# A change to a kernel

A Trainium2 kernel in Tile. Each change is traced through the code before it is run; then its result is given, and at the end why.

## The inputs

From the reference program:

~~~python
D_MODEL = 1024
BATCH = 1
SEQ = 1024
DEPTH = 1
HEAD_DIM = 64
BRANCH_WIDTH = D_MODEL // 2
A_GROUPS = ((128, 1), (512, 4), (2048, 16))
A_HEADS = BRANCH_WIDTH // HEAD_DIM
B_HEADS = BRANCH_WIDTH // HEAD_DIM
B_KV_HEADS = B_HEADS // 4
M_HEADS = 4
M_HEAD_DIM = BRANCH_WIDTH // M_HEADS
N_MEM = 256
GRID_W = 64
ROPE_THETA = 10000.0
Q_BLOCK = 128
NORM_EPS = 1e-6
NEG_INF = -1e30
N_BRANCHES = 3
A_QKV = 3 * len(A_GROUPS) * A_HEADS * HEAD_DIM
B_Q = B_HEADS * HEAD_DIM
B_KV = B_KV_HEADS * HEAD_DIM
M_Q = M_HEADS * M_HEAD_DIM
SPLIT_SIZES = (A_QKV, B_Q, B_KV, B_KV, M_Q, BRANCH_WIDTH, BRANCH_WIDTH, BRANCH_WIDTH, N_BRANCHES * D_MODEL)
IN_WIDTH = A_QKV + B_Q + 2 * B_KV + M_Q + 3 * BRANCH_WIDTH + N_BRANCHES * D_MODEL
kernel_name = 'hybrid_dilated_axial_memory_block'
_drawn_inputs = setup_inputs
def setup_inputs(seed: int = 0) -> dict:
    key = jax.random.key(seed)
    ks = jax.random.split(key, 16)
    nrm = jax.random.normal
    f32 = jnp.float32
    return {
        'x': nrm(ks[0], (BATCH, SEQ, D_MODEL), f32),
        'mem': nrm(ks[1], (BATCH, N_MEM, D_MODEL), f32),
        'g_pre': 1.0 + 0.05 * nrm(ks[2], (DEPTH, D_MODEL), f32),
        'w_in': nrm(ks[3], (DEPTH, D_MODEL, IN_WIDTH), f32) * D_MODEL ** -0.5,
        'b_merge': 0.1 * nrm(ks[4], (DEPTH, N_BRANCHES * D_MODEL), f32),
        'q_norm': 1.0 + 0.05 * nrm(ks[5], (DEPTH, HEAD_DIM), f32),
        'k_norm': 1.0 + 0.05 * nrm(ks[6], (DEPTH, HEAD_DIM), f32),
        'g_mem': 1.0 + 0.05 * nrm(ks[7], (DEPTH, D_MODEL), f32),
        'w_mem_kv': nrm(ks[8], (DEPTH, D_MODEL, 2 * M_Q), f32) * D_MODEL ** -0.5,
        'w_br_a': nrm(ks[9], (DEPTH, BRANCH_WIDTH, D_MODEL), f32) * BRANCH_WIDTH ** -0.5,
        'w_br_b': nrm(ks[10], (DEPTH, BRANCH_WIDTH, D_MODEL), f32) * BRANCH_WIDTH ** -0.5,
        'w_br_m': nrm(ks[11], (DEPTH, BRANCH_WIDTH, D_MODEL), f32) * BRANCH_WIDTH ** -0.5,
        'w_out': nrm(ks[12], (DEPTH, D_MODEL, D_MODEL), f32) * D_MODEL ** -0.5,
        'g_post': 1.0 + 0.05 * nrm(ks[13], (DEPTH, D_MODEL), f32),
    }
def setup_inputs(seed=0):
    import zlib
    import numpy as np
    out = dict(_drawn_inputs(seed))
    spreads = {}
    factors = {'q_norm': 10.486, 'k_norm': 3.782, 'g_mem': 8.0, 'w_br_a': 5.11}
    for name, (base, spread) in spreads.items():
        noise = np.random.default_rng([zlib.crc32(name.encode()), seed]).standard_normal(out[name].shape)
        drawn = base * np.exp(spread * noise) if base else spread * noise
        out[name] = __import__('jax').numpy.asarray(drawn.astype(out[name].dtype))
    for name, factor in factors.items():
        out[name] = (out[name] * factor).astype(out[name].dtype)
    return out
~~~

## The kernel

This version passes the check below. Parts that the changes do not touch are left out, as marked.

~~~python
from contextlib import ExitStack
import numpy as np
import concourse.bass as bass
import concourse.tile as tile
from concourse import mybir
from concourse._compat import with_exitstack
F32 = mybir.dt.float32
R = mybir.dt.float32r
AF = mybir.ActivationFunctionType
OP = mybir.AluOpType
AX = mybir.AxisListType
D = 1024
S = 1024
NT = 8
P = 128
EPS = 1e-6
HD = 64
DIL = (1, 4, 16)
C_ID, C_GP, C_GM, C_BM, C_END = 0, 130, 138, 146, 426
B_COS, B_SIN, B_QN, B_QS, B_KN, B_KS = 0, 512, 170, 234, 298, 362
M_SCALE = 128 ** -0.5
def key_blocks(g):
    if g == 2:
        return [(c, 128) for c in range(0, S, 128)]
    L = S // DIL[g]
# ... lines 26 to 31 left out
def window(g, T):
    if g == 2:
        return T * 128, T * 128 + 128, 384
    L = S // DIL[g]
    c0 = (T * 128) // L * L
    lo = max(T * 128 - 64, c0)
    hi = min(T * 128 + 192, c0 + L)
    return lo, hi, lo - (T * 128 - 64) + 64
@with_exitstack
def block(ctx: ExitStack, tc: tile.TileContext, x, xT, memT, cst, msk, bcst, tabA, gpost,
          wu, wv, wb, wmem, wbr, wout, out):
    nc = tc.nc
    V, A, G, PE = nc.vector, nc.scalar, nc.gpsimd, nc.tensor
    const = ctx.enter_context(tc.tile_pool(name="const", bufs=1))
    hp = ctx.enter_context(tc.tile_pool(name="hp", bufs=16))
    wp = ctx.enter_context(tc.tile_pool(name="wp", bufs=2))
    ps = ctx.enter_context(tc.tile_pool(name="ps", bufs=1, space=bass.MemoryType.PSUM))
    dram = ctx.enter_context(tc.tile_pool(name="dram", bufs=1, space=bass.MemoryType.DRAM))
    def psd():
        return ps.tile([P, 512], F32, name="d", tag="d", bufs=2)
# ... lines 52 to 61 left out
    def pss1():
        return bank["p"].tile([P, 512], F32, name="s1", tag="s1", bufs=bank["n"][1])
    def pst():
        return bank["p"].tile([P, 4, 128], F32, name="tr", tag="t", bufs=bank["n"][2])
# ... lines 66 to 70 left out
    ident = cs[:, C_ID:C_ID + 128]
# ... lines 72 to 81 left out
    def split(dst_h, dst_l, src):
        A.activation(dst_h, src, AF.Copy)
        V.tensor_tensor(dst_l, src, dst_h.bitcast(F32), op=OP.subtract)
    extra = []
    def load_w(src, n=1024):
# ... lines 87 to 100 left out
    def rstd_of(dst, ssq, n, post=None):
# ... lines 102 to 129 left out
        for _ in range(count):
# ... lines 131 to 166 left out
    def add_filler(j):
        spilled.add(j)
        def evac(half, p):
# ... lines 170 to 172 left out
            nc.sync.dma_start(thd[j, :, half * 512:half * 512 + 512], th)
        add_unit(wu[U_M + j], evac)
    def add_gate(i, p_):
        def evac(half, p):
            th = fp["p"].tile([P, 512], F32, name="fth", bufs=2)
            V.tensor_tensor(th, p, rb[:, half * 512:half * 512 + 512], op=OP.mult)
            A.activation(p, th, AF.Tanh, scale=0.5)
            V.scalar_tensor_tensor(th, p, 1.0, th, op0=OP.add, op1=OP.mult)
            nc.sync.dma_start(g2d[i, p_, :, half * 512:half * 512 + 512], th)
        add_unit(wu[U_G + 4 * i + p_], evac)
    g2d = dram.tile([3, 4, P, S], F32, name="g2d")
# ... lines 184 to 190 stand in the diff
    vdr = dram.tile([3, 4, S, 128], F32, name="vdr")
    def pool(name, side="left"):
        p = tc.tile_pool(name=name, bufs=1, side=side, reuse_waits="tile")
        return p, p.__enter__()
    def close(p):
        p.__exit__(None, None, None)
    startp, st = pool("start")
    kvp, kvl = pool("kvl", "right")
    mlp, ml = pool("ml", "right")
    mbp, mb = pool("mb", "right")
    KS = kvl.tile([P, 2, S], R, name="KS")
# ... lines 202 to 207 left out
    acc = st.tile([P, S], F32, name="acc")
    def cols_of(col, acc, n):
        p = pst()
        for T in range(n):
# ... lines 212 to 215 left out
        for T in range(n):
# ... lines 217 to 230 left out
    def fetch_wb(c0):
        raws = []
# ... lines 233 to 235 left out
        return raws, mb.tile([P, 8, 256], R, name="wbh"), mb.tile([P, 8, 256], R, name="wbl")
    def load_wb(c0):
        raws, th, tl = fetch_wb(c0)
# ... lines 239 to 252 left out
    def qk_norm_rope(p, nh, T, Ct, St, post, dst):
# ... lines 254 to 262 left out
        pv = p[:, :w].rearrange("p (h d) -> p h d", h=nh)
# ... lines 264 to 277 left out
        V.tensor_reduce(ss, t2, axis=AX.X, op=OP.add)
        G.tensor_tensor(ss, ss, rsq[n][:, :, None].to_broadcast([P, 2, 2]), op=OP.mult)
        G.tensor_scalar(ss, ss, EPS, None, op0=OP.add)
# ... lines 281 to 286 left out
        V.tensor_tensor(t1, t1, t2, op=OP.add)
        return t1, ss
    late = []
    def kv_out(n, kn):
        tp = pst()
# ... lines 292 to 294 left out
        for kv in range(2):
            src = tp[kv * 64:kv * 64 + 64, 0:2, :].rearrange("p t q -> p (t q)")
# ... lines 297 to 301 left out
        banks = [pss1(), pss1(), pss1(), pso()]
# ... lines 303 to 316 left out
        G.tensor_tensor(rsq, rcol, rcol, op=OP.mult)
# ... lines 318 to 323 left out
        mh.append(st.tile([P, 4, 256], R, name=f"mh{c}", tag=f"xk{2 + c}"))
        mlo.append(st.tile([P, 4, 256], R, name=f"ml{c}", tag=f"xk{4 + c}"))
# ... lines 326 to 361 left out
        for T in range(NT):
# ... lines 363 to 383 left out
    for nm in ("Ck", "Sk", "Cq", "Sq"):
# ... lines 385 to 397 left out
    banks = kv_proj()
# ... lines 399 to 410 left out
        late.append(lambda n=n: kv_out(n, kns[n]))
# ... lines 412 to 417 left out
        mm.append(st.tile([P, 2], F32, name="col"))
# ... lines 419 to 422 left out
        mm.append(st.tile([P, 256], F32, name="mbc"))
# ... lines 424 to 430 left out
        V.tensor_tensor(wl, raw, wh.bitcast(F32), op=OP.subtract)
# ... lines 432 to 484 left out
        for _ in range(4):
            yield 250
        st = {}
# ... lines 488 to 566 left out
    half = [slice(0, 512), slice(512, 1024)]
    with tc.tile_pool(name="ba", bufs=1, reuse_waits="tile") as ba:
        fp["p"] = ba
        QQ = {}
        def q_prep(T):
            if T:
                QQ[T] = (ba.tile([P, 8, 128], R, name="QH", bufs=2), ba.tile([P, 8, 128], R, name="QL", bufs=2))
            QH, QL = [v.rearrange("p (j e) q -> p e j q", e=2) for v in QQ[T]]
# ... lines 575 to 603 left out
        def b_att():
            st = {}
            blocks = []
            def row_max(i, x):
# ... lines 608 to 611 left out
                QH, _ = QQ[T]
# ... lines 613 to 617 left out
            def shift(i):
                T, kv = divmod(i, 2)
                tp = pst()
# ... lines 621 to 623 left out
            def scores(i, kt):
                T, kv = divmod(i, 2)
                d = st[i]
                QH, QL = QQ[T]
# ... lines 628 to 638 left out
            def pv(i):
# ... lines 640 to 712 left out
        V.reciprocal(rl, rl)
        nc.sync.dma_start(rld.rearrange("h (a b) -> (h a) b", b=64), rl)
    close(qp)
    close(kvp)
    end_psum()
    phase_psum("ps_v", s1=6)
    v_first = ready.pop(len(queue))
    manual = tc.manual_schedule(engines={ET.Activation, ET.DVE, ET.Pool, ET.SP})
    manual.__enter__()
    lo, hi = half
# ... lines 723 to 730 stand in the diff
    def wslot(j):
        return wp.tile([P, 1024], R, name=("wh", "wl")[j])
# ... lines 733 to 744 stand in the diff
    vv = [vp.tile([P, 512], F32, name=f"vv{j}") for j in range(4)]
    vy = [vp.tile([P, 512], F32, name=f"vy{j}") for j in range(4)]
    SB, TB_ = {}, {}
    def parts_of(t):
        return t[:, lo], t[:, hi]
    def blocks_at(i, k):
# ... lines 751 to 753 left out
        if i == 3 and k < 2:
            SB[i, k], t = wslot(0), wslot(1)
# ... lines 756 to 782 left out
    def v_store(r, g, T, src, late_=False):
        A.activation(r, src, AF.Copy, scale=rcol[:, T:T + 1])
# ... lines 785 to 788 left out
        V.tensor_tensor(r, ps_, z, op=OP.add)
        return lambda: v_store(r, VG[1 + u], 4 * t + j, r, u + t > 0)
    def v_evac(i, j, ps_):
        nm = PRODUCTS[i][0]
# ... lines 793 to 800 left out
        dst = vy if nm == "S3" else vv
        V.tensor_tensor(dst[j], ps_, vv[j], op=OP.add)
# ... lines 803 to 807 left out
            OT[r] = [vp.tile([P, 512], F32, name=x) for x in ("vot", "vgt", "vrt")]
# ... lines 809 to 821 left out
            MO[k] = [tr.tile([P, S], F32, name=f"m{x}", tag=f"T1{2 * (k % 2) + j}") for j, x in enumerate("og")]
# ... lines 823 to 829 left out
    seq = [(p_, g) for p_ in range(4) for g in range(3)]
# ... lines 831 to 833 left out
    NQ, last = len(seq), len(pairs) - 1
    BL = {n: {} for n in range(len(pairs))}
    def load_pair(n, u):
        if u == 0 or n == 0:
            BL[n][u] = wp.tile([P, 1024], F32, name="wr", bufs=WR)
        else:
            BL[n][u] = sr.tile([P, 1024], F32, name="rw", bufs=2)
        nc.sync.dma_start(BL[n][u], wu[pairs[n][1][u]])
    def own_blocks(n):
        wh = wp.tile([P, 1024], R, name="wh")
        wl = wp.tile([P, 1024], R, name="wl")
# ... lines 845 to 851 stand in the diff
        u, v, op = {1: lambda: (part(n, 2), part(n, 3), OP.add), 2: lambda: (to[1], part(n, 0), OP.subtract),
                    3: lambda: (part(n, 0), part(n, 2), OP.subtract),
                    4: lambda: (part(n, 1), to[2], OP.subtract)}[j]()
        G.tensor_tensor(to[j], u, v, op=op)
    turn = [0]
    def v_banks():
        turn[0] ^= 1
        return [pss1() for _ in range(4)] if turn[0] else [pss1(), pss1(), psd(), psd()]
    FIRST = 16
    steps_v = [(None, e, k) for e in range(2) for k in range(8)] + [(i, 0, k) for i in range(7) for k in range(4)]
    left = []
    for n, (i, e, k) in enumerate(steps_v):
# ... lines 864 to 886 left out
        for nm, s0 in (("S1", 7), ("S3", 11), ("S2", 17), ("S4", 21)):
            if 0 <= n - s0 < 4:
                sum_at(nm, n - s0)
        for stage in (2, 1, 0):
            r, at = divmod(n - 6 - (0, 2, 3)[stage], 4)
            if at == 0 and 0 <= r < 8:
                operand(r, stage)
            r, at = divmod(n - 4 - (0, 2, 3)[stage], 6)
            if at == 0 and 0 <= r < 4:
                operand_m(r, stage)
        if n == FIRST + 10:
            for j in range(2):
                nc.sync.dma_start(tab[j], tabA[:, j])
        if n == FIRST + 17:
            V.tensor_tensor(tab[0], tab[0], rb, op=OP.mult)
            G.tensor_tensor(tab[1], tab[1], rb, op=OP.mult)
# ... lines 903 to 919 stand in the diff
                    left.append(lambda b=now[j], T=4 * e + j: [lambda: v_store(rs(), VG[0], T, b)])
                else:
                    left.append(lambda i=i, j=j, b=now[j]: v_evac(i, j, b))
# ... lines 923 to 925 left out
    close(vpp)
    srp, sr = pool("sr")
    rpp, rp = pool("rope", "right")
    def half_of(ap, half, g):
        if g == 0:
            return ap[:, half * 512:half * 512 + 512]
# ... lines 932 to 940 stand in the diff
          "B22": [(hh[k + 4][:, hi], hl[k + 4][:, hi]) for k in range(4)]}
    PRODUCT = {"1": ("A11", "B11"), "2": ("A12", "B21"), "3": ("S2", "T2"), "4": ("S1", "T1"),
# ... lines 943 to 960 stand in the diff
            banks_of[n, "abc"["142".index(x)]] = pss1()
        if x == "7" and n == last:
            banks_of[n, "d"] = psd()
        return banks_of[n, "b" if x in "46" else "c" if x == "2" else "d" if x == "7" and n == last else "a"]
    def prod(n, x):
        an, bn = PRODUCT[x]
        dst = bank_for(n, x)
        ah, al = [v.rearrange("p (k f) -> p k f", k=4) for v in BL[n][an]]
        terms = [t for k in range(4) for t in (
            (ah[:, k], TB[bn][k][0]), (ah[:, k], TB[bn][k][1]), (al[:, k], TB[bn][k][0]))]
# ... lines 971 to 974 left out
    def rs_():
        return sr.tile([P, 512], F32, name="rs", bufs=3)
    RT, QO = {}, {}
    def out_qk(n, u, t, x, z):
# ... lines 979 to 986 left out
        for dst, by in zip(RT[n, u], tab):
            dst, src, by = half_of(dst, t, g), x, by[:, half[t]]
            if g:
                dst = dst.rearrange("p r u -> p u r")
                src, by = [z.rearrange("p (u r) -> p u r", r=DIL[g]) for z in (src, by)]
# ... lines 992 to 1003 left out
    def rope_store(n, u):
        if (n, u) in QO:
            p_, g = pairs[n][2]
            nc.sync.dma_start(qkd[p_, g, u], QO.pop((n, u)))
    def out_gate(n, u, t, x, z):
        kind, _, who = pairs[n]
# ... lines 1010 to 1044 left out
    def qk_load(n):
        p_, g = seq[n]
        d = OPS[p_, g] = {}
        for u, nm in enumerate("qk"):
            d[nm] = aq.tile([P, S], F32, name=f"a{nm}", bufs=2)
            nc.sync.dma_start(d[nm], qkd[p_, g, u])
    def m_load(tile_):
        nc.sync.dma_start(tile_, od[2, len(MB)])
        MB.append(tile_)
    START = [(0, "1"), (0, "2"), (0, "4"), (0, "3"), (1, "1"), (0, "5"), (1, "4"), (0, "7"), (0, "6"), (1, "3"),
             (1, "2"), (1, "5")]
    order = list(START)
# ... lines 1057 to 1083 stand in the diff
            if x == "3":
                own_blocks(n + 1)
            j = {"4": 1, "3": 2, "2": 3, "5": 4}.get(x) if n > 1 else {"3": 1, "2": 2, "5": 3}.get(x)
            if j:
                weight_sum(n + 1, j, SF)
            if n == 1 and x == "5":
                weight_sum(2, 4, SF)
            if x == ("4" if n > 1 else "3") and n + 2 <= last:
                load_pair(n + 2, 0)
                load_pair(n + 2, 1)
# ... lines 1094 to 1110 left out
    accs, YR, YW, YT = [], {}, {}, {}
# ... lines 1112 to 1126 left out
    def y_units():
        for m, (i, f) in enumerate(Y_STEPS):
# ... lines 1129 to 1132 left out
            for e, h in enumerate(half):
                s = psd()
                terms = []
# ... lines 1136 to 1144 left out
                else:
                    V.scalar_tensor_tensor(th[:, h], th[:, h], 1.0, s, op0=OP.add, op1=OP.mult)
                    G.tensor_tensor(accs[f][:, h], accs[f][:, h], th[:, h], op=OP.add)
# ... lines 1148 to 1153 left out
    filled = [0]
    def fill(n):
        for _ in range(n):
            next(filler)
# ... lines 1158 to 1165 stand in the diff
        then = evac(*before) if before else []
        tasks(n, nm)
        for f in then:
            if f:
                f()
        before = n, nm
        if (n, nm) == (NQ + 1, "1"):
            close(rpp)
            aqp, aq = pool("aqk", "right")
            qk_load(0)
            mask = aq.tile([P, 512], F32, name="mask")
# ... lines 1177 to 1184 left out
            y_split(0)
    for f in evac(*before):
        f()
    close(srp)
# ... lines 1189 to 1207 stand in the diff
                v = vdr[g, p_]
                if g == 2:
                    vv = v.rearrange("(u r) f -> u r f", r=16)
                    for z in range(2):
                        nc.sync.dma_start(vfull[z * 64:z * 64 + 64].rearrange("p b h d -> p b (h d)"), vv[:, z::2])
                    return
                if g == 0:
                    nc.sync.dma_start(vfull[:, 0:7].rearrange("p b h d -> p b (h d)"),
                                      v[64:960].rearrange("(b q) f -> q b f", q=128))
                else:
                    nc.sync.dma_start(vfull[:, 0:4].rearrange("p b h d -> p b (h d)"),
                                      v.rearrange("(u r) f -> u r f", r=4)[64:192])
                for z in range(2):
                    zs, f = slice(z * 64, z * 64 + 64), slice(z * 64, z * 64 + 64)
                    if g == 0:
                        nc.sync.dma_start(vpart[zs, 0:2, z], v.rearrange("(b q) f -> q b f", q=64)[:, 0::15, f])
                    else:
# ... lines 1225 to 1230 stand in the diff
            def turned(T, h):
                lo, hi, _ = window(g, T)
                return hi - lo == 192 and (h == 0) == (blocks_of(T)[0][2] == 64)
# ... lines 1234 to 1247 stand in the diff
                        if turned(T, h):
                            c = lo + blocks_of(T)[0][2]
                            cuts = [(0, c, hi), (hi - c, lo, c)]
                        for o, a, c in cuts:
                            PE.matmul(raws[T][h][:, o:o + c - a], qa[hs, T * 128:T * 128 + 128], ka[hs, a:c],
# ... lines 1253 to 1275 stand in the diff
                pp = aa.tile([P, 4, 128], F32, name="app", bufs=6)
# ... lines 1277 to 1283 stand in the diff
                    for h in range(2):
                        add(h, h, f)
                        add(2, h, e)
                    k = 3
                else:
# ... lines 1289 to 1295 stand in the diff
                    V.tensor_copy(pp[:, :k], tp[:, :k])
                else:
                    A.activation(pp[:, :k], tp[:, :k], AF.Copy)
# ... lines 1299 to 1347 stand in the diff
            GG[1, k] = aa.tile([P, S], F32, name="ot", bufs=2)
            nc.sync.dma_start(GG[1, k], od[1, k])
        def b_split(k):
            split(hh[k + 4], hl[k + 4], GG.pop((1, k)))
        def a_load(k, both=True):
# ... lines 1353 to 1361 stand in the diff
        def combine(p_):
# ... lines 1363 to 1400 stand in the diff
                nc.sync.dma_start(od[0, p_], ogs[2])
            return dict(fetch=fetch, weights=weights, weights2=weights2, load=load, weigh=weigh, add=add, store=store,
                        ogs=ogs)
        items = [item(n, *x) for n, x in enumerate(seq)]
        NQS = 4 * len(items)
        def at(q):
            return (items[q // 4], q % 4) if 0 <= q < NQS else (None, 0)
# ... lines 1408 to 1417 stand in the diff
                if j == 1:
                    COM[p_] = combine(p_ - 1)
                    COM[p_]["fetch"]()
# ... lines 1421 to 1432 stand in the diff
                    c["store"]()
            if n == 0 and j or n == 1 and j == 0:
                b_load((j - 1) % 4)
            if n == 0 and j > 1 or n == 1 and j < 2:
                b_split((j - 2) % 4)
            for k, q in ((0, 33), (1, 37)):
                x = 4 * n + j - q
                if x == 0:
                    a_load(k)
                elif x == 2:
                    a_mult(k)
                elif x == 3:
                    a_split(k)
            if (n, j) == (9, 3):
                a_load(2, False)
            elif (n, j) == (11, 0):
                a_mult(2, COM[3]["ogs"][2])
            elif (n, j) == (11, 1):
# ... lines 1451 to 1514 stand in the diff
    close(trp)
    end_psum()
    phase_psum("ps_o", s2=3)
    mgp, mg = pool("mg")
    wo = [(hh[k + 4], hl[k + 4]) for k in range(4)]
    wo += [(mg.tile([P, D], R, name=f"woh{k}"), mg.tile([P, D], R, name=f"wol{k}")) for k in range(4, 8)]
    raws = {}
    def wo_load(k):
        raws[k] = mg.tile([P, D], F32, name="raw", bufs=3)
        nc.sync.dma_start(raws[k], wout[k])
    def out_operand():
        return wp.tile([P, 8, 128], R, name="wh"), wp.tile([P, 8, 128], R, name="wl")
    def out_split(ah, al, T, k):
        src = accs[k][:, T * 128:T * 128 + 128]
# ... lines 1529 to 1542 left out
    for T in range(NT):
# ... lines 1544 to 1547 left out
        sv = pss().rearrange("p a b -> p (a b)")
        cuts = [(0, 512), (512, 1024)] if T < NT - 1 else [(0, 512), (512, 768), (768, 1024)]
        terms = []
# ... lines 1551 to 1573 left out
        else:
            sq = fo.tile([P, 512], F32, name="fsq", bufs=1)
            for h, (a, b) in enumerate(cuts):
                A.activation(sq[:, :b - a], parts[h], AF.Square, accum_out=ss[:, h:h + 1])
# ... lines 1578 to 1582 left out
            G.tensor_tensor(ss[:, 3:4], ss[:, 3:4], mhalf[:, 0:1], op=OP.pow)
            for h, (a, b) in enumerate(cuts):
                c = slice(a, b)
                V.scalar_tensor_tensor(res[:, c], res[:, c], ss[:, 3:4], xt[:, c], op0=OP.mult, op1=OP.add)
# ... lines 1587 to 1593 stand in the diff
KV_K = 5
WR, KV_STEP, RB_WAIT, KN_PAD = 2, 700, 1500, 2800.0
LAG_S, LAG_T, LAG_P, LAG_F = 10, 12, 14, 15
# ... lines 1597 to 1608 left out
def layout(inp):
# ... lines 1610 to 1654 left out
    def angles(pos, dr):
        half = dr // 2
# ... lines 1657 to 1666 left out
    cr, sr = angles(t // 64, 32)
# ... lines 1668 to 1682 left out
def kernel(**inputs):
# ... lines 1684 to 1689 left out
    for n in _ORDER:
        a = np.ascontiguousarray(arr[n])
        arrays[f"in_{n}"] = a
        args.append(nc.dram_tensor(f"in_{n}", a.shape, mybir.dt.from_np(a.dtype), kind="ExternalInput").ap())
    args.append(nc.dram_tensor("out_0", (S, D), F32, kind="ExternalOutput").ap())
# ... lines 1695 to 1698 left out
~~~

## The check

Each version is built for the chip and then run in the instruction-level simulator with its race detector on. The run must end, and the outputs must be finite and agree with the reference within bounds. A version can fail by a data race, a semaphore race, a deadlock, NaN or inf, wrong values, a read of memory that it has not written, or a refusal by the build. The simulator fills memory that was never written with NaN and refuses most reads of bytes that still belong to an earlier tile. Tile gives a tile its slot at its first write; tiles of one tag take their slots in the order in which the code first writes them, while other ready work may be reordered; a deadlock over slots is found when the kernel is built. The race detector takes semaphore waits and drains, with what follows from them, as order. Queue order serves between TensorE's matmuls and transposes, except in the row-tile case below; on another engine it does not order a compute instruction's write after an earlier compute instruction's read, whatever the distance. It also counts as data races, when nothing orders them, two engines on one PSUM bank and 32-partition quadrant, reads included; two matmuls from different row tiles of one tiling mode into one bank and quadrant; and two Pool instructions in which different Q7 cores both read or both write the same 16 partitions, the cores being counted from each operand's start partition. A wait on an engine's compute instruction covers its earlier compute instructions. Most reads of SBUF or PSUM bytes last written under another tensor's name are refused, padding included.

## Change 1, to the kernel above

~~~diff
--- before.py
+++ after.py
@@ -184,7 +184,7 @@
     od = dram.tile([3, 4, P, S], F32, name="od")
     lbd = dram.tile([8, S], F32, name="lbd")
     rld = dram.tile([8, S], F32, name="rld")
-    std = dram.tile([4, 2, 3, 2, S], F32, name="std")
+    std = dram.tile([4, 3, 4 * S], F32, name="std")
     wgd = dram.tile([4, 2, 3, S], F32, name="wgd")
     qkd = dram.tile([4, 3, 2, P, S], F32, name="qkd")
     tsd = dram.tile([4, 4, P, 512], F32, name="tsd")
@@ -723,8 +723,9 @@
     tbp, tb = pool("tb")
     tab = [tb.tile([P, S], F32, name=f"tab{j}") for j in range(2)]
     vpp, vp = pool("vp")
+    t23p, t23 = pool("t23", "right")
     trp, tr = pool("tr", "right")
-    T1 = []
+    T1, T2, T3 = [], [], []
     PRODUCTS = (("A11", "B11"), ("A12", "B21"), ("S2", "T2"), ("S3", "T3"), ("S4", "B22"), ("S1", "T1"), ("A22", "T4"))
     def slot():
         return vp.tile([P, 1024], R, name="sl", bufs=8)
@@ -733,12 +734,13 @@
     slots0 = [slot() for _ in range(4)]
     def rs():
         return vp.tile([P, 512], F32, name="vr", bufs=5)
-    raw1 = vp.tile([P, 4, 512], F32, name="sum1")
+    raw1 = t23.tile([P, 4, 512], F32, name="sum1", tag="ac3")
     for i in range(2):
         nc.sync.dma_start(raw1[:, 2 * i:2 * i + 2], wv[VG[0], :, 4 + 2 * i:6 + 2 * i])
     VR = {}
+    VT = {"A11": "ac0", "A21": "ac1", "A12": "ac2", "A22": "vA22"}
     for nm, u, kh in (("A21", 1, 0), ("A11", 0, 0), ("A22", 1, 1), ("A12", 0, 1)):
-        VR[nm] = vp.tile([P, 4, 512], F32, name=f"v{nm}")
+        VR[nm] = (vp if nm == "A22" else t23).tile([P, 4, 512], F32, name=f"v{nm}", tag=VT[nm])
         for i in range(2):
             nc.sync.dma_start(VR[nm][:, 2 * i:2 * i + 2], wv[VG[1 + u], :, 4 * kh + 2 * i:4 * kh + 2 * i + 2])
     VR.update(S1=raw1, S3=VR["A21"], S2=VR["A11"], S4=VR["A12"])
@@ -845,7 +847,11 @@
         split(wh, wl, BL[n][0])
         for j in range(2):
             BL[n][("A11", "A12")[j]] = wh[:, half[j]], wl[:, half[j]]
-    S0 = {}
+    def t_load(nm, T, j):
+        t = t23.tile([P, 2, S], R, name=f"{nm}{j}", tag=f"ac{j + 2 * (nm == 'T3')}")
+        for i in range(2):
+            T.append(t[:, i])
+            nc.sync.dma_start(parts_of(t[:, i])[1].bitcast(F32), tsd[int(nm[1]) - 1, 2 * j + i])
     def part(n, j):
         return BL[n][j // 2][:, half[j % 2]]
     def weight_sum(n, j, to):
@@ -903,17 +909,12 @@
         if n == FIRST + 16:
             load_pair(0, 0)
             load_pair(0, 1)
-        if n == FIRST + 25:
+        if n == FIRST + 21:
             own_blocks(0)
-        if n in (FIRST + 23, FIRST + 24, FIRST + 25):
-            j = n - FIRST - 22
-            S0[j] = vp.tile([P, 512], F32, name="s0", tag=("vot", "vgt", "vrt")[j - 1])
-            weight_sum(0, j, S0)
-        if n in (FIRST + 26, FIRST + 27):
-            nm = f"S{n - FIRST - 25}"
-            t = wslot(n - FIRST - 26)
-            split(*parts_of(t), S0[n - FIRST - 25])
-            BL[0][nm] = parts_of(t)
+        if n - FIRST in (15, 16):
+            t_load("T2", T2, n - FIRST - 15)
+        if n - FIRST in (19, 23):
+            t_load("T3", T3, (n - FIRST - 19) // 4)
         if k == end:
             for j in range(4):
                 if i is None:
@@ -932,9 +933,11 @@
         n = S // DIL[g] // 2
         return ap.rearrange("p (r u) -> p r u", r=DIL[g])[:, :, half * n:half * n + n]
     CH = [sr.tile([P, 2, 512], R, name="ch", bufs=5)]
+    p1, v_, y_ = [sr.tile([P, 512], F32, name=f"sp{j}") for j in range(3)]
+    load_pair(1, 0)
+    load_pair(1, 1)
     SF = {j: sr.tile([P, 512], F32, name=f"sf{j}") for j in (1, 2, 3, 4)}
-    p1, v_, y_ = [sr.tile([P, 512], F32, name=f"sp{j}") for j in range(3)]
-    TB = {"T1": [parts_of(t) for t in T1],
+    TB = {**{f"T{i + 1}": [parts_of(t) for t in ts] for i, ts in enumerate((T1, T2, T3))},
           "T4": [(hh[k][:, hi], hl[k][:, hi]) for k in range(4)],
           "B11": [(hh[k][:, lo], hl[k][:, lo]) for k in range(4)],
           "B21": [(hh[k + 4][:, lo], hl[k + 4][:, lo]) for k in range(4)],
@@ -943,18 +946,16 @@
                "5": ("S3", "T3"), "6": ("S4", "B22"), "7": ("A22", "T4")}
     def block_of(n, nm):
         src = part(n, 3) if nm == "A22" else SF[int(nm[1])]
-        t = CH.pop() if CH else sr.tile([P, 2, 512], R, name="ch", bufs=5)
-        split(t[:, 0], t[:, 1], src)
-        BL[n][nm] = t[:, 0], t[:, 1]
+        if n == 0 and nm in ("S1", "S2"):
+            h, l = parts_of(wslot(int(nm[1]) - 1))
+        else:
+            t = CH.pop() if CH else sr.tile([P, 2, 512], R, name="ch", bufs=5)
+            h, l = t[:, 0], t[:, 1]
+        split(h, l, src)
+        BL[n][nm] = h, l
     def split_block(nm, k):
         h, l = TB[nm][k]
         split(h, l, l.bitcast(F32))
-    load_pair(1, 1)
-    for nm in ("T2", "T3"):
-        TB[nm] = [parts_of(sr.tile([P, S], R, name=f"{nm}{k}")) for k in range(4)]
-        for k in range(4):
-            nc.sync.dma_start(TB[nm][k][1].bitcast(F32), tsd[int(nm[1]) - 1, k])
-    load_pair(1, 0)
     banks_of = {}
     def bank_for(n, x):
         if x in "142":
@@ -1057,27 +1058,26 @@
     for n in range(2, len(pairs)):
         order += [(n, "1"), (n - 1, "7"), (n - 1, "6")] + [(n, x) for x in ("4325" if n < last else "437526")]
     def tasks(n, x):
-        if n == 0:
-            blocks = {"2": [(0, "S3")], "4": [(0, "A22")], "3": [(0, "S4")], "5": [(1, "S2")], "7": [(1, "S3")],
-                      "6": [(1, "A22")]}.get(x, ())
-        elif n == 1:
-            blocks = {"1": [(1, "S1")], "7": [(2, "S3")], "6": [(2, "A22")], "2": [(1, "S4")], "5": [(2, "S1")]}.get(x, ())
+        if n < 2:
+            blocks = {(0, "1"): [(0, "S1"), (0, "S2")], (0, "3"): [(0, "S3")], (1, "1"): [(1, "S1")], (0, "5"): [(0, "A22")],
+                      (1, "4"): [(0, "S4")], (0, "7"): [(1, "S2")], (0, "6"): [(1, "S3")], (1, "3"): [(1, "A22")],
+                      (1, "2"): [(1, "S4")], (1, "5"): [(2, "S1")], (1, "7"): [(2, "S3")], (1, "6"): [(2, "A22")]}.get((n, x), ())
         else:
             blocks = {"1": [(n, "S2")], "2": [(n, "S4")]}.get(x, [])
             if n < last:
                 blocks = {"7": [(n + 1, "S3")], "6": [(n + 1, "A22")], "5": [(n + 1, "S1")]}.get(x, blocks)
         for m, nm in blocks:
             block_of(m, nm)
-        if n == 0 and x in "24":
-            for k in (0, 1) if x == "2" else (2, 3):
-                split_block("T3", k)
+        for nm, k in {(0, "1"): [("T2", 0), ("T2", 1), ("T2", 2), ("T2", 3)], (0, "3"): [("T3", 0), ("T3", 1)],
+                      (1, "1"): [("T3", 2), ("T3", 3)]}.get((n, x), ()):
+            split_block(nm, k)
+        j = {(0, "2"): 1, (0, "4"): 2, (0, "3"): 3, (1, "4"): 4}.get((n, x))
+        if j:
+            weight_sum(1, j, SF)
         if n == 0:
             if x == "4":
                 own_blocks(1)
-            j = {"2": 1, "4": 2, "3": 3, "5": 4}.get(x)
-            if j:
-                weight_sum(1, j, SF)
-            if x == "3":
+            if x == "5":
                 for u in range(2):
                     load_pair(2, u)
         elif n < last:
@@ -1158,8 +1158,6 @@
         filled[0] += n
     for j in (1, 2, 3, 4):
         weight_sum(0, j, SF)
-    for k in range(4):
-        split_block("T2", k)
     before = None
     for n, nm in order:
         prod(n, nm)
@@ -1189,19 +1187,22 @@
     close(tbp)
     end_psum()
     phase_psum("ps_a", s1=4, t=2)
-    myp, my = pool("my")
-    accs += [my.tile([P, S], F32, name=f"acc{f}") for f in range(8)]
+    for f in range(4):
+        t = t23.tile([P, 2, S], F32, name=f"acc{f}", tag=f"ac{f}")
+        accs += [t[:, 0], t[:, 1]]
     cbp, cb = pool("cb", "right")
     with tc.tile_pool(name="aa", bufs=1, reuse_waits="tile") as aa:
-        vfull = aa.tile([P, 8, 2, 64], F32, name="avs")
-        vpart = aa.tile([P, 8, 2, 64], F32, name="avp")
-        G.memset(vpart, 0.0)
-        og_count = [0]
+        vbufs = [(aa.tile([P, 8, 2, 64], F32, name=f"avs{j}"), aa.tile([P, 8, 2, 64], F32, name=f"avp{j}"))
+                 for j in range(2)]
+        for _, t in vbufs:
+            G.memset(t, 0.0)
+        comb = cb.tile([P, 3, 2, 2, NT], F32, name="comb")
         def item(n, p_, g):
             blocks = key_blocks(g)
             d, st, raws = {}, {}, {}
             full = [i for i, b in enumerate(blocks) if b[1] == 128]
             part = [i for i, b in enumerate(blocks) if b[1] == 64]
+            vfull, vpart = vbufs[n % 2]
             place = {b: (vfull, i) for i, b in enumerate(full)}
             place.update({b: (vpart, i) for i, b in enumerate(part)})
             def values():
@@ -1225,6 +1226,13 @@
                         for e in range(2):
                             nc.sync.dma_start(vpart[zs, e::2, z], v[768 * e:768 * e + 256].rearrange(
                                 "(q r) f -> q r f", r=4)[:, :, f])
+            def sums(T, h, q):
+                t = d["sts"]
+                if n == len(seq) - 1:
+                    return t[:, h, q, T:T + 1]
+                if g == 1:
+                    return t[:, T // 2, 2 * h + q, T % 2:T % 2 + 1]
+                return t[:, 2 * h + q, T:T + 1]
             def blocks_of(T):
                 lo, hi, _ = window(g, T)
                 return [(i, c - lo, m) for i, (c, m) in enumerate(blocks) if lo <= c < hi]
@@ -1234,14 +1242,15 @@
             def scores(b):
                 if b == 0:
                     d["ops"] = OPS.pop((p_, g))
-                    d["sts"] = cb.tile([P, 2, 2, NT], F32, name="sts", bufs=2)
+                    d["sts"] = comb[:, 2] if n == len(seq) - 1 else cb.tile(
+                        [P, *((4, 8), (4, 4, 2), (4, 8))[g]], F32, name="sts", bufs=2)
                 qa, ka = d["ops"]["q"], d["ops"]["k"]
                 banks = [pss1(), pss1()]
                 for j in range(2):
                     T = 2 * b + j
                     lo, hi, _ = window(g, T)
-                    n = hi - lo
-                    raws[T] = [x[:, j * 256:j * 256 + n] for x in banks]
+                    w = hi - lo
+                    raws[T] = [x[:, j * 256:j * 256 + w] for x in banks]
                     for h in range(2):
                         hs = slice(h * 64, h * 64 + 64)
                         cuts = [(0, lo, hi)]
@@ -1253,23 +1262,22 @@
                                       start=True, stop=True)
             def masked(T):
                 lo, hi, mo = window(g, T)
-                n = hi - lo
+                w = hi - lo
                 sv = raws.pop(T)
-                pr = st[T] = aa.tile([P, 512], F32, name="pra", bufs=5)
+                pr = st[T] = aa.tile([P, 512], F32, name="pra", bufs=6)
                 for h in range(2):
                     m = (192 - 192 * h) if turned(T, h) else mo
-                    V.tensor_tensor_reduce(pr[:, h * n:h * n + n], sv[h], mask[:, m:m + n], 1.0, 3.0e38, OP.add,
-                                           OP.min, d["sts"][:, h, 0, T:T + 1])
+                    V.tensor_tensor_reduce(pr[:, h * w:h * w + w], sv[h], mask[:, m:m + w], 1.0, 3.0e38, OP.add,
+                                           OP.min, sums(T, h, 0))
             def exps(T):
                 lo, hi, mo = window(g, T)
-                n = hi - lo
+                w = hi - lo
                 for h in range(2):
-                    src, sts = st[T][:, h * n:h * n + n], d["sts"]
-                    A.activation(src, src, AF.Exp, scale=-1.0, bias=sts[:, h, 0, T:T + 1],
-                                 accum_out=sts[:, h, 1, T:T + 1])
+                    src = st[T][:, h * w:h * w + w]
+                    A.activation(src, src, AF.Exp, scale=-1.0, bias=sums(T, h, 0), accum_out=sums(T, h, 1))
             def trans(T):
                 lo, hi, mo = window(g, T)
-                n = hi - lo
+                w = hi - lo
                 pr = st[T]
                 kb = blocks_of(T)
                 tp = pst()
@@ -1277,7 +1285,7 @@
                 terms = [[], []]
                 def add(slot, h, i):
                     terms[h].append((place[i], h, pp[:, slot]))
-                if n == 192:
+                if w == 192:
                     f, e = [[b[0] for b in kb if b[2] == m][0] for m in (128, 64)]
                     for slot, c in enumerate((0, 256, 128)):
                         PE.transpose(tp[:, slot, :], pr[:, c:c + 128], ident)
@@ -1289,7 +1297,7 @@
                     k = 0
                     for i, c, m in kb:
                         for h in range(2):
-                            PE.transpose(tp[:, k, :], pr[:, h * n + c:h * n + c + 128], ident)
+                            PE.transpose(tp[:, k, :], pr[:, h * w + c:h * w + c + 128], ident)
                             add(k, h, i)
                             k += 1
                 if T % 2:
@@ -1299,49 +1307,41 @@
                 st[T] = terms
             def pv(b):
                 if b == 0:
-                    d["og"] = OG[p_, g] = tr.tile([P, S], F32, name="og", tag=f"T1{og_count[0] % 4}")
-                    og_count[0] += 1
+                    d["og"] = OG[p_, g] = tr.tile([P, S], F32, name="og", tag=f"T1{n % 4}")
                 og = d["og"]
-                ov = pst().rearrange("p a b -> p (a b)")
+                ov = psd()
                 for j in range(4):
                     terms = st.pop(4 * b + j)
-                    n = len(terms[0])
-                    for i in range(n):
+                    c = len(terms[0])
+                    for i in range(c):
                         for h in range(2):
                             (vt, x), z, pp = terms[h][i]
                             PE.matmul(ov[h * 64:h * 64 + 64, j * 128:j * 128 + 128], vt[:, x, z], pp,
-                                      start=i == 0, stop=i == n - 1)
+                                      start=i == 0, stop=i == c - 1)
                 if g == 0:
+                    dst = og.rearrange("p (r u) -> p r u", r=16)[:, :, 32 * b:32 * b + 32]
+                    src = ov.rearrange("p (u r) -> p r u", r=16)
+                elif g == 1:
+                    dst = og.rearrange("p (e r v) -> p r e v", e=4, r=4)[:, 2 * b:2 * b + 2]
+                    src = ov.rearrange("p (r v e) -> p r e v", r=2, e=4)
+                else:
                     dst, src = og[:, b * 512:b * 512 + 512], ov
-                else:
-                    r = DIL[g] // 2
-                    dst = og.rearrange("p (u r) -> p r u", r=DIL[g])[:, b * r:b * r + r]
-                    src = ov.rearrange("p (r u) -> p r u", r=r)
                 A.activation(dst, src, AF.Copy)
             def stats():
-                sts = d["sts"]
-                tp = pst()
-                PE.transpose(tp[0:32, 0, :], sts.rearrange("p h s t -> p (h s t)"), ident)
-                sr = cb.tile([32, 128], F32, name="sr", bufs=1)
-                if g == 0:
-                    A.activation(sr.rearrange("p (b a) -> p b a", b=16), tp[0:32, 0, :].rearrange("p (a b) -> p b a", b=16), AF.Copy)
-                elif g == 1:
-                    A.activation(sr.rearrange("p (b a) -> p b a", b=4), tp[0:32, 0, :].rearrange("p (a b) -> p b a", b=4), AF.Copy)
+                tp = psd()[0:32, 0:128]
+                PE.transpose(tp, d["sts"].rearrange("p a b -> p (a b)" if g != 1 else "p a b c -> p (a b c)"), ident)
+                sr = cb.tile([32, 128], F32, name="sr", bufs=2)
+                row = std[p_, g]
+                if g == 2:
+                    A.activation(sr, tp, AF.Copy)
+                    for r in range(4):
+                        nc.sync.dma_start(row.rearrange("(t b r i) -> r t b i", t=8, b=2, r=4)[r],
+                                          sr[8 * r:8 * r + 8].rearrange("t (b i) -> t b i", b=2))
                 else:
-                    A.activation(sr, tp[0:32, 0, :], AF.Copy)
-                for h in range(2):
-                    for q in range(2):
-                        row = sr[(h * 2 + q) * 8:(h * 2 + q) * 8 + 8]
-                        dst = std[p_, h, g, q]
-                        if g == 0:
-                            nc.sync.dma_start(dst.rearrange("(b t a) -> t b a", b=16, t=8),
-                                              row.rearrange("p (b a) -> p b a", b=16))
-                        elif g == 1:
-                            for f in range(2):
-                                nc.sync.dma_start(dst.rearrange("(e r f a) -> f r e a", e=4, r=4, f=2)[f],
-                                                  row[f:f + 7:2].rearrange("p (e a) -> p e a", e=4))
-                        else:
-                            nc.sync.dma_start(dst.rearrange("(t a) -> t a", t=8), row)
+                    k = (16, 4)[g]
+                    A.activation(sr.rearrange("p (b a) -> p b a", b=k), tp.rearrange("p (a b) -> p b a", b=k), AF.Copy)
+                    nc.sync.dma_start(row.rearrange("(b r a) -> r b a", b=k, r=32),
+                                      sr.rearrange("r (b a) -> r b a", b=k))
             return dict(values=values, scores=scores, masked=masked, exps=exps, trans=trans, pv=pv, stats=stats)
         OG, GG = {}, {}
         def b_load(k):
@@ -1353,9 +1353,10 @@
             GG[0, k] = [aa.tile([P, S], F32, name="ot", bufs=2) for _ in range(1 + both)]
             for t, src in zip(GG[0, k], (g2d, od)):
                 nc.sync.dma_start(t, src[0, k])
-        def a_mult(k, o=None, t=slice(0, S)):
-            g_ = GG[0, k][0]
-            V.scalar_tensor_tensor(g_[:, t], (GG[0, k][1] if o is None else o)[:, t], 0.5, g_[:, t], op0=OP.mult, op1=OP.mult)
+        def a_mult(k, o=None, i=slice(0, 64)):
+            g_ = GG[0, k][0].rearrange("p (i b) -> p i b", b=16)[:, i]
+            o = (GG[0, k][1] if o is None else o).rearrange("p (b i) -> p i b", b=16)[:, i]
+            V.scalar_tensor_tensor(g_, o, 0.5, g_, op0=OP.mult, op1=OP.mult)
         def a_split(k, t=slice(0, S)):
             assert y_done[0] >= 8
             split(hh[k][:, t], hl[k][:, t], GG[0, k][0][:, t])
@@ -1363,38 +1364,36 @@
             ogs = [OG.pop((p_, x)) for x in range(3)]
             c, wgt = {}, [None] * 3
             def fetch():
-                c["t"] = cb.tile([P, 3, 2, 16], F32, name="cpt", bufs=1)
-                for h in range(2):
-                    nc.sync.dma_start(c["t"][h * 64:h * 64 + 64], std[p_, h].rearrange("g s (i e) -> i g s e", e=16))
+                c["t"] = cb.tile([32, 3, 2, 64], F32, name="cpt", bufs=1)
+                nc.sync.dma_start(c["t"].rearrange("c g q i -> c g (q i)"),
+                                  std[p_].rearrange("g (c x) -> c g x", c=32))
             def weights():
                 cpt = c["t"]
-                mn = cb.tile([P, 16], F32, name="cmn", bufs=2)
+                mn = cb.tile([32, 64], F32, name="cmn", bufs=1)
                 V.tensor_tensor(mn, cpt[:, 0, 0], cpt[:, 1, 0], op=OP.min)
                 V.tensor_tensor(mn, mn, cpt[:, 2, 0], op=OP.min)
-                eg = c["e"] = cb.tile([P, 3, 16], F32, name="ceg", bufs=1)
-                V.tensor_tensor(eg, cpt[:, :, 0], mn[:, None, :].to_broadcast([P, 3, 16]), op=OP.subtract)
+                eg = c["e"] = cb.tile([32, 3, 64], F32, name="ceg", bufs=1)
+                V.tensor_tensor(eg, cpt[:, :, 0], mn[:, None, :].to_broadcast([32, 3, 64]), op=OP.subtract)
                 A.activation(eg, eg, AF.Exp, scale=-1.0)
             def weights2():
                 cpt, eg = c["t"], c["e"]
-                dn = cb.tile([P, 3, 16], F32, name="cdn", bufs=1)
+                dn = cb.tile([32, 3, 64], F32, name="cdn", bufs=1)
                 V.tensor_tensor(dn, eg, cpt[:, :, 1], op=OP.mult)
-                ds_ = cb.tile([P, 16], F32, name="cds", bufs=2)
+                ds_ = cb.tile([32, 64], F32, name="cds", bufs=1)
                 V.tensor_tensor(ds_, dn[:, 0], dn[:, 1], op=OP.add)
                 V.tensor_tensor(ds_, ds_, dn[:, 2], op=OP.add)
                 V.reciprocal(ds_, ds_)
-                V.tensor_tensor(eg, eg, ds_[:, None, :].to_broadcast([P, 3, 16]), op=OP.mult)
+                V.tensor_tensor(eg, eg, ds_[:, None, :].to_broadcast([32, 3, 64]), op=OP.mult)
                 for h in range(2):
-                    nc.sync.dma_start(wgd[p_, h].rearrange("g (i e) -> i g e", e=16), eg[h * 64:h * 64 + 64])
-            def load():
-                for g in range(3):
-                    wgt[g] = aa.tile([P, S], F32, name="wgt", bufs=3)
+                    nc.sync.dma_start(wgd[p_, h].rearrange("g (b i) -> b g i", b=16),
+                                      eg.rearrange("(b h) g i -> h b g i", h=2)[h])
+            def load(*gs):
+                for g in gs:
+                    wgt[g] = aa.tile([P, S], F32, name="wgt", bufs=2)
                     for h in range(2):
                         nc.sync.dma_start(wgt[g][h * 64:h * 64 + 64], wgd[p_, h, g:g + 1].to_broadcast([64, S]))
-            def weigh(g, e):
-                a = slice(32 * e, 32 * e + 32)
-                wv = wgt[g].rearrange("p (b a) -> p a b", b=16)[:, a]
-                ogv = ogs[g].rearrange("p (a b) -> p a b", b=16)[:, a]
-                V.tensor_tensor(ogv, ogv, wv, op=OP.mult)
+            def weigh(g, t=slice(0, S), by=None):
+                V.tensor_tensor(ogs[g][:, t], ogs[g][:, t], wgt[g] if by is None else by, op=OP.mult)
             def add(g, t=slice(0, S), E=G):
                 E.tensor_tensor(ogs[g][:, t], ogs[g][:, t], ogs[g - 1][:, t], op=OP.add)
             def store():
@@ -1408,10 +1407,9 @@
         COM = {}
         def other(n, j):
             p_, g = divmod(n, 3)
-            if j == 0 and n:
-                items[n - 1]["stats"]()
-            if j == 2 and n < len(items):
-                items[n]["values"]()
+            if j == 2:
+                if n + 1 < len(items):
+                    items[n + 1]["values"]()
                 if n + 2 < len(items):
                     qk_load(n + 2)
             if g == 0 and n:
@@ -1421,12 +1419,13 @@
                 elif j == 2:
                     COM[p_]["weights"]()
                 elif j == 3:
-                    COM[p_]["load"]()
+                    COM[p_]["load"](0, 1)
             if g == 1 and p_:
                 c = COM[p_]
                 if j < 3:
-                    c["weigh"](j, 0)
-                    c["weigh"](j, 1)
+                    c["weigh"](j)
+                    if j == 0:
+                        c["load"](2)
                     if j:
                         c["add"](j)
                 elif p_ < 3:
@@ -1451,64 +1450,89 @@
                 a_split(2)
             elif (n, j) == (11, 2):
                 a_load(3, False)
+            if (n, j) == (11, 1):
+                lse_load()
         def early_part(n, j):
             if n % 3 == 0 and n and j == 3:
                 COM[n // 3]["weights2"]()
-        fill(3)
+        LR = []
+        def lse_load():
+            LR.append(cb.tile([16, 512], F32, name="lse"))
+            for b in range(2):
+                nc.sync.dma_start(LR[0].rearrange("r (h b i) -> b r h i", h=4, b=2)[b],
+                                  std[3, 0:2].rearrange("g (t b h i) -> b (g t) h i", t=8, b=2, h=4)[b])
+        def lse_turn():
+            tp = psd().rearrange("p (a b) -> p a b", a=4)
+            for x in range(4):
+                PE.transpose(tp[:, x, 0:16], LR[0][:, 128 * x:128 * x + 128], ident[0:16, 0:16])
+            A.activation(comb[:, 0:2].rearrange("p g h q t -> p g (h q) t"),
+                         tp[:, :, 0:16].rearrange("p x (g t) -> p g x t", g=2), AF.Copy)
+        def last_weights():
+            mn = cb.tile([P, 2, NT], F32, name="lmn")
+            e = cb.tile([P, 3, 2, NT], F32, name="leg")
+            dn = cb.tile([P, 3, 2, NT], F32, name="ldn")
+            ds_ = cb.tile([P, 2, NT], F32, name="lds")
+            V.tensor_tensor(mn, comb[:, 0, :, 0], comb[:, 1, :, 0], op=OP.min)
+            V.tensor_tensor(mn, mn, comb[:, 2, :, 0], op=OP.min)
+            V.tensor_tensor(e, comb[:, :, :, 0], mn[:, None].to_broadcast([P, 3, 2, NT]), op=OP.subtract)
+            A.activation(e, e, AF.Exp, scale=-1.0)
+            V.tensor_tensor(dn, e, comb[:, :, :, 1], op=OP.mult)
+            V.tensor_tensor(ds_, dn[:, 0], dn[:, 1], op=OP.add)
+            V.tensor_tensor(ds_, ds_, dn[:, 2], op=OP.add)
+            V.reciprocal(ds_, ds_)
+            V.tensor_tensor(e, e, ds_[:, None].to_broadcast([P, 3, 2, NT]), op=OP.mult)
+            return e
+        def spread(e, g, z, bank_):
+            for j in range(4):
+                T = 4 * z + j
+                for h in range(2):
+                    PE.matmul(bank_[h * 64:h * 64 + 64, j * 128:j * 128 + 128],
+                                 e[:, g, h, T:T + 1].to_broadcast([P, 64]), ident, start=True, stop=True)
+            return bank_
+        items[0]["values"]()
         items[0]["scores"](0)
         for T in range(2):
             items[0]["masked"](T)
-        for q in range(NQS):
+        fill(12)
+        for q in range(NQS + 2):
             it, j = at(q)
             pr, pj = at(q - 1)
             nx, nj = at(q + 1)
-            f = (2, 3, 2, 1) if j % 2 == 0 else (1, 1, 1, 1)
-            it["exps"](2 * j)
-            early_part(q // 4, j)
-            fill(f[0])
+            if it:
+                for e in range(2):
+                    it["exps"](2 * j + e)
             if nx:
                 nx["scores"](nj)
-            fill(f[1])
-            if j % 2:
-                (it if j == 3 else at(q - 2)[0] or it)["pv"](j // 2 ^ 1) if q > 1 else None
-            it["exps"](2 * j + 1)
-            if pr:
-                pr["trans"](2 * pj)
-            fill(f[2])
-            if nx:
-                nx["masked"](2 * nj)
-            if pr:
-                pr["trans"](2 * pj + 1)
-            fill(f[3])
-            if nx:
-                nx["masked"](2 * nj + 1)
-            other(q // 4, j)
-        it = items[-1]
-        fill(3)
-        it["trans"](6)
-        fill(3)
-        it["trans"](7)
-        fill(3)
-        it["stats"]()
-        it["pv"](1)
+                for e in range(2):
+                    nx["masked"](2 * nj + e)
+            if pr and q:
+                for e in range(2):
+                    pr["trans"](2 * pj + e)
+            if j == 0 and 0 < q < NQS:
+                items[q // 4 - 1]["stats"]()
+            if q % 2 and q > 2:
+                items[(q - 2) // 4]["pv"]((q - 2) % 4 // 2)
+            if it:
+                fill(7 if q % 2 == 0 else 5)
+                other(q // 4, j)
+            elif q == NQS:
+                lse_turn()
+                fill(12)
+                e = last_weights()
+            else:
+                fill(12)
         c = combine(3)
-        fill(9)
-        c["fetch"]()
-        fill(8)
-        c["weights"]()
-        c["weights2"]()
-        fill(8)
-        c["load"]()
-        fill(8)
-        for e in range(2):
-            t = half[e]
+        ws = [[spread(e, g, z, pss1()) for z in range(2)] for g in range(2)]
+        fill(12)
+        ws.append([spread(e, 2, z, pst().rearrange("p a b -> p (a b)")) for z in range(2)])
+        for z in range(2):
             for g in range(3):
-                c["weigh"](g, e)
+                c["weigh"](g, half[z], ws[g][z])
                 if g:
-                    c["add"](g, t, V)
-            a_mult(3, c["ogs"][2], t)
-            a_split(3, t)
-            fill(12)
+                    c["add"](g, half[z], G if g == 1 or z == 0 else V)
+        for z in range(2):
+            a_mult(3, c["ogs"][2], slice(32 * z, 32 * z + 32))
+            a_split(3, half[z])
         fill(16 * 24 - filled[0])
     close(cbp)
     close(aqp)
@@ -1587,7 +1611,7 @@
                 (nc.scalar if h == 1 else nc.sync).dma_start(out[t, c], res[:, c])
     close(fop)
     close(mgp)
-    close(myp)
+    close(t23p)
     end_psum()
 START_PAD, END_PAD = 700, 300
 MN_A, MN_B = 0, 7
~~~

### Trace

1. Hunks, in order.
- `std` becomes `[4, 3, 4 * S]`.
- Pool `t23` (right side) with tags `ac0` to `ac3` takes the V-phase tensors A11, A21, A12 and `sum1`, then T2/T3, later `accs`.
- `S0` is dropped, and `t_load` replaces the T2/T3 loads in `sr`.
- `block_of`, `tasks` and the splits move; n=0 blocks S1 and S2 go to `wslot` tiles.
- `my` is dropped; `vfull`/`vpart` are doubled; `comb` is added.
- `sums` gives new layouts to `sts`; `n` becomes `w` or `c`.
- `pv` and `stats` take `psd()`; `og` is written in residue-major order.
- `a_mult` permutes back; the combine works on 32 partitions; `wgt` has 2 buffers.
- `other` moves values and stats; `lse_load`, `lse_turn`, `last_weights` and `spread` are new.
- The q loop is rewritten; the close becomes `t23p`.

2. Do the `ac` tags have clean handovers? `v*` tiles are [P,4,512] fp32, 8 KiB. T2/T3 are [P,2,1024], 8 KiB, and each acc pair is 8 KiB. The user order is A11, T2[0], acc0 on `ac0`; A21, T2[1] on `ac1`; A12, T3[0] on `ac2`; sum1, T3[1] on `ac3`. `t_load` runs at n = 31, 32, 35, 39. Product S2 (A11's buffer) occupies steps 24 to 27, S3 28 to 31, S4 32 to 35, S1 36 to 39. The lines that read VR into blocks are left out, so whether each read precedes its load in code cannot be fully closed. The printed sums end at n = 24, and nothing visible conflicts.

3. Are the T blocks split before use? Start order is (0,1),(0,2),(0,4),(0,3),(1,1),(0,5). Product 3 uses T2, which is split in `tasks(0,"1")`. Product 5 uses T3, whose halves are split in tasks (0,3) and (1,1), both before `prod(0,"5")`. S2 is built at (0,1), S3 at (0,3), S4 at (1,4) before (0,6). The order holds.

4. Does `std` agree among writers? The target is offset b16*256 + hq*64 + i, with t = 16i + b16.
- g=0: row R = hq*8+T and column a*16+b give b*256 + R*8 + a = b*256 + hq*64 + (8T+a). This matches.
- g=1: R = r4*8 + hq*2 + f, so b*1024 + R*32 + a = (4b+r4)*256 + hq*64 + 32f + a. This matches.
- g=2: t*512 + b*256 + r*64 + i has residue 2t+b. This matches.
The `(c x)` fetch gives c = 2*b16+h and x = (q i), which fits `cpt`.

5. Does `og` share that order? For g=0, `(r u)` gets t = 16u+r. For g=1, `(e r v)` puts residue 4e+r at row v, and the source `(r v e)` has u = 4v+e. g=2 is already residue-major. `a_mult` reads `(b i)` as `i b` against the natural `(i b)`. All consistent.

6. Slots in the new loop. At q, `pra` holds T pairs of q-1, q, q+1: 6 tiles, `bufs=6`. For `app`: pv at q=3 uses T0..3 after T4,5 were made, 6 tiles; at q=5 the item-1 pair reuses T2,3, freed at q=3. `sts` with 2 buffers: item n+1's is written at 4n+3, and item n-1's stats were at 4n. `og` tag n%4: item 3p+4 reuses item 3p at j=3, after `add(1)` at j=1. Sound.

7. PSUM. s1=4, t=2, d=2 makes 8 banks. The filler holds at most one `d` bank across a pause in the printed lines; stats and pv take the other, and each is released by one Activation copy. That copy does not wait for the filler. Closed if slots come from the free pool.

8. Tail. `lse_load` puts (g t) on 16 rows and (h b i) on columns; four transposes give `tp[:, x, (g t)]`, copied to `comb[:, 0:2]`. Item 11 writes `comb[:, 2]` directly. `spread` multiplies a broadcast column by the identity, so every output row is e over 128 positions. Each `weigh` then has one PSUM input, which VectorE may take. The `add` on `G` is SBUF only. `std[3,1]` is stored at q=44 and read at q=45.

9. The regular combine: who writes `wgd` before `load`? The sequence in `other` for g=0, n=3: j=1 does `combine(0)` and `fetch`; j=2 does `weights`; j=3 does `COM[p_]["load"](0, 1)`. The only writer of `wgd` is `weights2`: `nc.sync.dma_start(wgd[p_, h].rearrange(...), ...)`. Its only call is in `early_part`: `COM[n // 3]["weights2"]()`. The old loop had `early_part(q // 4, j)` after the first exps; the diff removes that line. The old tail's `c["weights2"]()` is removed too.

10. Could another call stand elsewhere? The new loop calls exps, scores, masked, trans, stats, pv, fill, other, `lse_turn` and `last_weights`. It is printed whole, down to `close(trp)`. `other` is covered by printed lines and hunks: combine, fetch, weights, load, weigh, add, store, b_load, b_split, a_load, a_mult, a_split, values, qk_load, lse_load. None calls `early_part` or `weights2`. The final weights use `last_weights`, which writes no `wgd`. So `wgd` has no writer anywhere.

11. First trip to the fault: q=15, n=3, j=3. `load(0, 1)` issues DMAs from `wgd[0, h, g:g+1]` broadcast to 64 partitions, into `wgt`. These bytes were never written. At q=16 `weigh(0)` would multiply item 0's `og` by them. The same recurs at n=6 and n=9. No timing can change it.

12. Weighing. Layouts, slot counts and tail operands agree where printed; the handover in step 2 rests partly on hidden lines but shows no fault. The dropped `early_part` call is certain: a DRAM tile is read with no writer. The forecast is a read of unwritten memory at the first `load`; if the read were let through, NaN would follow from the fill, which is the second choice.

Verdict before the run: it reads memory that it has not written, or goes out of bounds (chance of passing: 3 in 100).

### Result

The version produced NaN or inf.

~~~text
NonfiniteError: wgd_108 has 65536 nan elements, 100%
~~~

## Trying a fix

Steps 9 to 11 found this fault. The tensor `wgd_108` is `wgd`, and its 65536 NaN elements are one [64, S] broadcast read in `load`, 64 by 1024. A repair must restore the `early_part` call ahead of `other` in the same pass of the loop.

~~~diff
--- before.py
+++ after.py
@@ -1502,4 +1502,5 @@
                 for e in range(2):
                     it["exps"](2 * j + e)
+                early_part(q // 4, j)
             if nx:
                 nx["scores"](nj)
~~~

At q = 15, 27 and 39 `weights2` now follows `weights` by one pass and stores all 3 rows of both heads before `load(0, 1)` reads them. Its source partition 2b + h agrees with the fetch, and each of its tiles has a single user per combine. It adds no PSUM tile. What remains is a second fault that the NaN hid, in the late weights, the residue order or the left-out lines; the printed layouts agree, so passing is likely. Chance of passing: 85 in 100.

The patched version was refused by the build.

~~~text
ValueError: Not enough space for pool "aa" with 56 kb per partition, max_allocated=0 in MemoryType.SB. There was 55.25 kb per partition left
  Pool allocated at kernel.py:1194
  line 1721, in kernel: block(tc, *args)
~~~

### A second try, on top of the first

The first try's cause stands, as `weights2` now runs, but its patch fell short. Its dead call had also hidden the tiles `cdn` and `cds` from the space count. They take 3 * 64 * 4 = 768 bytes and 64 * 4 = 256 bytes per partition, together 1 KB in `cb`. The pool `aa` needs 56 kb and 55.25 kb is left, where 56.25 kb was left before the call came back. A repair must win back 0.75 KB. The product with `cpt[:, :, 1]` can stay in those bytes, which nothing reads afterwards. The sum `ds_` can take the slot of `mn`, whose last reader is the subtraction in `weights`. Together they return the whole 1 KB, where the first alone would leave exactly 56 kb.

~~~diff
--- before.py
+++ after.py
@@ -1378,7 +1378,7 @@
             def weights2():
                 cpt, eg = c["t"], c["e"]
-                dn = cb.tile([32, 3, 64], F32, name="cdn", bufs=1)
+                dn = cpt[:, :, 1]
                 V.tensor_tensor(dn, eg, cpt[:, :, 1], op=OP.mult)
-                ds_ = cb.tile([32, 64], F32, name="cds", bufs=1)
+                ds_ = cb.tile([32, 64], F32, name="cds", tag="cmn", bufs=1)
                 V.tensor_tensor(ds_, dn[:, 0], dn[:, 1], op=OP.add)
                 V.tensor_tensor(ds_, ds_, dn[:, 2], op=OP.add)
~~~

The pool `cb` returns to the size with which change 1 was built, so `aa` has 56.25 kb for its 56 kb. The product overwrites its own input element for element, and the next `fetch` waits for the last use of `cpt`. The tag `cmn` alternates between `mn` and `ds_` in code order, and each is last read before the other is written, so no slot deadlock arises. A numeric fault or a race in parts that have not yet run with written weights is the remaining risk, and a smaller one. Chance of passing: 84 in 100.

The patched version passed the check.

The pass confirms the restored call and shows that at least the missing 0.75 KB was won back; neither of the two space edits was run alone, and the patched version was not run on a chip. The patch cures the fault and gives up only separate slots for `cdn` and `cds`. "A repair must restore the `early_part` call" is too strong: `weights2` called in `other` just before `load(0, 1)` would do. The 56.25 kb is computed, not printed.

## Why change 1 failed

A DRAM tile that is read needs a write ordered before the read; the rule is from the code and the check, which fills unwritten memory with NaN. The old loop kept it by calling `early_part` ahead of `other`, and the old tail by calling `weights2` itself. On a chip three of the four combines would multiply `og` by whatever that DRAM held.

The second rule is of space: a tile takes its bytes only when the code that creates it runs during the build, so a helper without a caller is missing from the total.

The trace in hindsight. The cause was reached exactly, but step 12 ranked a refused unwritten read first and NaN second, and the check reported NaN. Steps 9 and 10 decided it by listing every caller of `weights2`, and step 11 named the trip, q = 15. The trace counted PSUM banks and slots but never the SBUF total with `weights2` running, so it missed the shortage that the first try met. Step 2 rested partly on left-out reads of `VR`, and step 7 on the left-out part of the filler. The patched version keeps the `ac` tags, the `std` and `og` layouts and the new tail, so its pass supports those in the simulator.

To carry over. When a change rewrites a scheduling loop, list each helper that the old loop and its tail called and find its call in the new one, above all a helper that is the sole writer of a DRAM tile still read later. When a lost call is put back, add the tiles that it creates to the space total.
